# Stick-breaking attention: plain fp32 score products with the two heads interleaved, a new step order, and new query/key buffering

A Trainium2 kernel in Tile, reviewed for correctness before it was run.

## The reference

~~~python
import math
import jax, jax.numpy as jnp
from jax import lax
import numpy as np
D_MODEL = 1024
BATCH = 1
SEQ = 512
DEPTH = 2
S5_WIDTH = D_MODEL // 2
S5_GROUP = 16
S5_GROUPS = S5_WIDTH // S5_GROUP
S5_STATE = 64
DT_MIN = 1e-3
DT_MAX = 1e-1
SB_WIDTH = D_MODEL - S5_WIDTH
SB_HEAD_DIM = 64
SB_HEADS = SB_WIDTH // SB_HEAD_DIM
SB_BLOCK = 128
EVEN_IN = S5_WIDTH + 3 * SB_WIDTH
CONV_WIDTH = D_MODEL
CONV_SIZE = 31
FFN_HIDDEN = 4 * D_MODEL
N_EVEN = (DEPTH + 1) // 2
N_ODD = DEPTH // 2
DEEPNORM_ALPHA = (2 * DEPTH) ** 0.25
DEEPNORM_BETA = (8 * DEPTH) ** -0.25
LN_EPS = 1e-5
kernel_name = "s5_stickbreak_conformer_deepnorm_hybrid"
def layer_norm(x, g, b):
    xf = x.astype(jnp.float32)
    mu = jnp.mean(xf, axis=-1, keepdims=True)
    var = jnp.mean(jnp.square(xf - mu), axis=-1, keepdims=True)
    y = (xf - mu) * lax.rsqrt(var + LN_EPS)
    return (y * g.astype(jnp.float32) + b.astype(jnp.float32)).astype(x.dtype)
def s5_mixer(u, lam_re, lam_im, log_dt, b_re, b_im, c_re, c_im, d, w_glu, b_glu):
    bsz, seq, _ = u.shape
    f32 = jnp.float32
    lam = lax.complex(jnp.minimum(lam_re.astype(f32), -1e-4), lam_im.astype(f32))
    dt = jnp.exp(log_dt.astype(f32))[:, None]
    lam_bar = jnp.exp(lam * dt)
    b_bar = ((lam_bar - 1) / lam)[..., None] * lax.complex(b_re.astype(f32), b_im.astype(f32))
    uf = u.astype(f32)
    ug = uf.reshape(bsz, seq, S5_GROUPS, S5_GROUP).astype(jnp.complex64)
    bu = jnp.einsum('blgp,gnp->blgn', ug, b_bar)
    a = jnp.broadcast_to(lam_bar, bu.shape)
    def combine(left, right):
        a_l, b_l = left
        a_r, b_r = right
        return a_r * a_l, a_r * b_l + b_r
    _, states = lax.associative_scan(combine, (a, bu), axis=1)
    c = lax.complex(c_re.astype(f32), c_im.astype(f32))
    y = jnp.real(jnp.einsum('blgn,gpn->blgp', states, c)).reshape(bsz, seq, S5_WIDTH)
    y = jax.nn.gelu(y + d.astype(f32) * uf).astype(u.dtype)
    h = y @ w_glu + b_glu
    val, gate = jnp.split(h, 2, axis=-1)
    return val * jax.nn.sigmoid(gate)
def stick_breaking_attention(q, k, v):
    bsz, seq, nh, hd = q.shape
    n_blk = seq // SB_BLOCK
    scale = hd ** -0.5
    kf = k.astype(jnp.float32)
    vf = v.astype(jnp.float32)
    key_pos = jnp.arange(seq)
    qb = q.reshape(bsz, n_blk, SB_BLOCK, nh, hd).transpose(1, 0, 2, 3, 4)
    def one_block(args):
        q_blk, blk = args
        q_pos = blk * SB_BLOCK + jnp.arange(SB_BLOCK)
        z = jnp.einsum('bqhd,bkhd->bhqk', q_blk.astype(jnp.float32), kf) * scale
        strict = key_pos[None, :] < q_pos[:, None]
        log_beta = jax.nn.log_sigmoid(z)
        log_keep = jnp.where(strict, jax.nn.log_sigmoid(-z), 0.0)
        after = lax.cumsum(log_keep, axis=3, reverse=True) - log_keep
        weights = jnp.where(strict, jnp.exp(log_beta + after), 0.0)
        return jnp.einsum('bhqk,bkhd->bqhd', weights, vf)
    out = lax.map(one_block, (qb, jnp.arange(n_blk)))
    return out.transpose(1, 0, 2, 3, 4).reshape(bsz, seq, nh * hd).astype(q.dtype)
def conformer_conv(x, w_pw1, b_pw1, w_dw, b_dw, ln_g, ln_b, w_pw2, b_pw2):
    h = x @ w_pw1 + b_pw1
    val, gate = jnp.split(h, 2, axis=-1)
    h = val * jax.nn.sigmoid(gate)
    h = lax.conv_general_dilated(
        h, w_dw[:, None, :], window_strides=(1,), padding=[(CONV_SIZE - 1, 0)],
        dimension_numbers=('NWC', 'WIO', 'NWC'), feature_group_count=CONV_WIDTH) + b_dw
    h = jax.nn.silu(layer_norm(h, ln_g, ln_b))
    return h @ w_pw2 + b_pw2
def sqrelu_mlp(x, w1, b1, w2, b2):
    return jnp.square(jax.nn.relu(x @ w1 + b1)) @ w2 + b2
def setup_inputs(seed: int = 0) -> dict:
    key = jax.random.key(seed)
    keys = jax.random.split(key, 40)
    counter = [0]
    def nk():
        k = keys[counter[0]]
        counter[0] += 1
        return k
    def nrm(shape, scale):
        return scale * jax.random.normal(nk(), shape, jnp.float32)
    D = D_MODEL
    x = nrm((BATCH, SEQ, D), 1.0)
    ln1_g = 1.0 + nrm((DEPTH, D), 0.02)
    ln1_b = nrm((DEPTH, D), 0.01)
    ln2_g = 1.0 + nrm((DEPTH, D), 0.02)
    ln2_b = nrm((DEPTH, D), 0.01)
    ffn_w1 = nrm((DEPTH, D, FFN_HIDDEN), D ** -0.5)
    ffn_b1 = nrm((DEPTH, FFN_HIDDEN), 0.01)
    ffn_w2 = nrm((DEPTH, FFN_HIDDEN, D), FFN_HIDDEN ** -0.5 * DEEPNORM_BETA)
    ffn_b2 = nrm((DEPTH, D), 0.01)
    col_scale = jnp.concatenate([jnp.ones((S5_WIDTH + 2 * SB_WIDTH,), jnp.float32),
                                 jnp.full((SB_WIDTH,), DEEPNORM_BETA, jnp.float32)])
    mix_w_in = nrm((N_EVEN, D, EVEN_IN), D ** -0.5) * col_scale
    mix_b_in = nrm((N_EVEN, EVEN_IN), 0.01)
    s5_lambda_re = -0.5 + nrm((N_EVEN, S5_GROUPS, S5_STATE), 0.01)
    s5_lambda_im = (jnp.pi * jnp.arange(S5_STATE, dtype=jnp.float32)
                    + nrm((N_EVEN, S5_GROUPS, S5_STATE), 0.01))
    s5_log_dt = jax.random.uniform(nk(), (N_EVEN, S5_GROUPS), jnp.float32,
                                   minval=math.log(DT_MIN), maxval=math.log(DT_MAX))
    s5_b_re = nrm((N_EVEN, S5_GROUPS, S5_STATE, S5_GROUP), (2 * S5_GROUP) ** -0.5)
    s5_b_im = nrm((N_EVEN, S5_GROUPS, S5_STATE, S5_GROUP), (2 * S5_GROUP) ** -0.5)
    s5_c_re = nrm((N_EVEN, S5_GROUPS, S5_GROUP, S5_STATE), (2 * S5_STATE) ** -0.5)
    s5_c_im = nrm((N_EVEN, S5_GROUPS, S5_GROUP, S5_STATE), (2 * S5_STATE) ** -0.5)
    s5_d = nrm((N_EVEN, S5_WIDTH), 1.0)
    s5_w_glu = nrm((N_EVEN, S5_WIDTH, 2 * S5_WIDTH), S5_WIDTH ** -0.5)
    s5_b_glu = nrm((N_EVEN, 2 * S5_WIDTH), 0.01)
    mix_w_out = nrm((N_EVEN, S5_WIDTH + SB_WIDTH, D), (S5_WIDTH + SB_WIDTH) ** -0.5 * DEEPNORM_BETA)
    mix_b_out = nrm((N_EVEN, D), 0.01)
    conv_w_pw1 = nrm((N_ODD, D, 2 * CONV_WIDTH), D ** -0.5)
    conv_b_pw1 = nrm((N_ODD, 2 * CONV_WIDTH), 0.01)
    conv_w_dw = nrm((N_ODD, CONV_SIZE, CONV_WIDTH), CONV_SIZE ** -0.5)
    conv_b_dw = nrm((N_ODD, CONV_WIDTH), 0.01)
    conv_ln_g = 1.0 + nrm((N_ODD, CONV_WIDTH), 0.02)
    conv_ln_b = nrm((N_ODD, CONV_WIDTH), 0.01)
    conv_w_pw2 = nrm((N_ODD, CONV_WIDTH, D), CONV_WIDTH ** -0.5 * DEEPNORM_BETA)
    conv_b_pw2 = nrm((N_ODD, D), 0.01)
    return {
        "x": x, "ln1_g": ln1_g, "ln1_b": ln1_b, "ln2_g": ln2_g, "ln2_b": ln2_b,
        "ffn_w1": ffn_w1, "ffn_b1": ffn_b1, "ffn_w2": ffn_w2, "ffn_b2": ffn_b2,
        "mix_w_in": mix_w_in, "mix_b_in": mix_b_in,
        "s5_lambda_re": s5_lambda_re, "s5_lambda_im": s5_lambda_im, "s5_log_dt": s5_log_dt,
        "s5_b_re": s5_b_re, "s5_b_im": s5_b_im, "s5_c_re": s5_c_re, "s5_c_im": s5_c_im,
        "s5_d": s5_d, "s5_w_glu": s5_w_glu, "s5_b_glu": s5_b_glu,
        "mix_w_out": mix_w_out, "mix_b_out": mix_b_out,
        "conv_w_pw1": conv_w_pw1, "conv_b_pw1": conv_b_pw1, "conv_w_dw": conv_w_dw,
        "conv_b_dw": conv_b_dw, "conv_ln_g": conv_ln_g, "conv_ln_b": conv_ln_b,
        "conv_w_pw2": conv_w_pw2, "conv_b_pw2": conv_b_pw2,
    }
def reference(x, ln1_g, ln1_b, ln2_g, ln2_b, ffn_w1, ffn_b1, ffn_w2, ffn_b2,
              mix_w_in, mix_b_in, s5_lambda_re, s5_lambda_im, s5_log_dt,
              s5_b_re, s5_b_im, s5_c_re, s5_c_im, s5_d, s5_w_glu, s5_b_glu,
              mix_w_out, mix_b_out, conv_w_pw1, conv_b_pw1, conv_w_dw, conv_b_dw,
              conv_ln_g, conv_ln_b, conv_w_pw2, conv_b_pw2):
    bsz, seq, _ = x.shape
    for layer in range(DEPTH):
        i = layer // 2
        if layer % 2 == 0:
            h = x @ mix_w_in[i] + mix_b_in[i]
            u, q, k, v = jnp.split(
                h, [S5_WIDTH, S5_WIDTH + SB_WIDTH, S5_WIDTH + 2 * SB_WIDTH], axis=-1)
            s5_out = s5_mixer(u, s5_lambda_re[i], s5_lambda_im[i], s5_log_dt[i],
                              s5_b_re[i], s5_b_im[i], s5_c_re[i], s5_c_im[i],
                              s5_d[i], s5_w_glu[i], s5_b_glu[i])
            head_shape = (bsz, seq, SB_HEADS, SB_HEAD_DIM)
            sb_out = stick_breaking_attention(q.reshape(head_shape), k.reshape(head_shape),
                                              v.reshape(head_shape))
            mix = jnp.concatenate([s5_out, sb_out], axis=-1) @ mix_w_out[i] + mix_b_out[i]
        else:
            mix = conformer_conv(x, conv_w_pw1[i], conv_b_pw1[i], conv_w_dw[i], conv_b_dw[i],
                                 conv_ln_g[i], conv_ln_b[i], conv_w_pw2[i], conv_b_pw2[i])
        x = layer_norm(DEEPNORM_ALPHA * x + mix, ln1_g[layer], ln1_b[layer])
        ffn = sqrelu_mlp(x, ffn_w1[layer], ffn_b1[layer], ffn_w2[layer], ffn_b2[layer])
        x = layer_norm(DEEPNORM_ALPHA * x + ffn, ln2_g[layer], ln2_b[layer])
    return x
_drawn_inputs = setup_inputs
def setup_inputs(seed=0):
    import zlib
    import numpy as np
    out = dict(_drawn_inputs(seed))
    spreads = {}
    factors = {'ln1_b': 3.763,
     'ln2_b': 3.84,
     'ffn_b1': 8.0,
     'ffn_b2': 6.274,
     'mix_b_in': 8.0,
     's5_lambda_re': 64.0,
     's5_lambda_im': 64.0,
     's5_log_dt': 64.0,
     's5_b_re': 64.0,
     's5_b_im': 64.0,
     's5_c_re': 64.0,
     's5_c_im': 64.0,
     's5_b_glu': 38.619,
     'mix_b_out': 7.657,
     'conv_b_pw1': 8.0,
     'conv_b_dw': 8.0,
     'conv_ln_g': 27.418,
     'conv_ln_b': 46.555,
     'conv_b_pw2': 7.878}
    for name, (base, spread) in spreads.items():
        noise = np.random.default_rng([zlib.crc32(name.encode()), seed]).standard_normal(out[name].shape)
        drawn = base * np.exp(spread * noise) if base else spread * noise
        out[name] = __import__('jax').numpy.asarray(drawn.astype(out[name].dtype))
    for name, factor in factors.items():
        out[name] = (out[name] * factor).astype(out[name].dtype)
    return out
~~~

## The kernel before

This version passed the check below.

Parts that the change does not touch are left out, as marked.

~~~python
import math
from contextlib import ExitStack
import concourse.bass as bass
import concourse.tile as tile
from concourse import mybir
from concourse.masks import make_identity
from concourse._compat import with_exitstack
F32 = mybir.dt.float32
F32R = mybir.dt.float32r
I32 = mybir.dt.int32
AF = mybir.ActivationFunctionType
ALU = mybir.AluOpType
PSUM = bass.MemoryType.PSUM
P = 128
T = 512
H = 256
D = 1024
KT = D // P
ALPHA = 4.0 ** 0.25
EPS = 1e-5
MAGIC = 12582912.0
LOG2E = 1.4426950408889634
LN2HI = 0.693359375
LN2LO = -2.12194440e-4
INV2PI = 0.15915494309189535
C1 = 6.28125
C2 = 0.0019350051879882812
C3 = 3.0199159819e-07
TWOPI = 6.2831850
GELU_C = 0.7978845608028654
GELU_A = 0.044715
CONV = 31
PE_TAPS = ((2, 6, 8, 9, 11, 14, 13, 14), (10, 10, 10, 10, 10, 10, 13, 8))
TAIL = "P60 P70 V60 V70 G61 G71 N0 P71 P61 V61 V71 N1".split()
DBUFS = 6
SPLIT_TILES = 2
FFN_BLOCKS = ((8, 8, 8, 8), (8, 8, 6, 4, 6))
LEAD = 6
TOGETHER = {'fl1': 2}
LN_ON_V = "abcd"
KEEP_FROM = 8
AHEAD = (5, 4)
FJ = 3
BEFORE = (1, 3, 1, 2)
ATT = "sC0 sA0 sB0 sB1 wC0 wB0 sC1 wB1 vB sA1 wA0 wC1 vC wA1 vA"
MIX_BUFS = (3, 4, 1, 4, 3)
WARM = 24
QK_BUFS = (1, 1)
TABLES_FIRST = (0, 1, 2, 3)
ORDER = "q0 s0 y0 s1 y1 a0 rows q1 s2 y2 a1 s3 y3 q2 gelu a2 q3 glu a3".split()
class Weights:
    def __init__(self, tc, ahead):
        self.tc, self.nc, self.ahead = tc, tc.nc, ahead
        self.slots, self.units, self.raw, self.urgent, self.fence, self.hold = [], [], None, True, None, False
        self.done, self.got, self.chunk, self.ready, self.kept = 0, 0, {}, {}, {}
    def add_slots(self, pool, n):
        self.slots += [(pool, len(self.slots) + i) for i in range(n)]
    def fetch(self, i):
        key, src, nk, ncol, off, width = self.units[i]
        if key not in self.chunk:
            self.chunk[key] = self.raw.tile([P, nk, width], F32, tag="raw", name=f"raw{i}", bufs=2)
            self.nc.sync.dma_start(self.chunk[key], src)
    def prep_to(self, n):
        if self.urgent:
            with self.tc.high_priority():
                self._prep(n)
        else:
            self._prep(n)
    def _prep(self, n):
        nc = self.nc
        while self.done < min(n, len(self.units)):
            key, src, nk, ncol, off, width = self.units[self.done]
            if key[0] == "split":
                pool, s = self.slots[self.done % len(self.slots)]
                w = tuple(pool.tile([P, nk, ncol], F32R, tag=f"w{x}{s}", name=f"w{x}{self.done}", bufs=1) for x in ("hi", "lo"))
                for x, d in zip(w, self.kept[key[1]]):
                    nc.gpsimd.dma_start(x, d)
                self.ready[self.done] = w
# ... lines 79 to 83 left out
            hi = pool.tile([P, nk, ncol], F32R, tag=f"whi{s}", name=f"whi{self.done}", bufs=1)
            lo = pool.tile([P, nk, ncol], F32R, tag=f"wlo{s}", name=f"wlo{self.done}", bufs=1)
            if key[0] == "q":
                i0 = nc.scalar.mul(hi, raw, 0.125).ins
                i1 = nc.vector.scalar_tensor_tensor(lo, raw, 0.125, hi.bitcast(F32), op0=ALU.mult, op1=ALU.subtract).ins
            else:
                i0 = nc.scalar.copy(hi, raw).ins
                i1 = nc.vector.tensor_sub(lo, raw, hi.bitcast(F32)).ins
            if self.fence:
                self.tc.add_manual_dep(i0, self.fence[0], NOSYNC, reason="behind the layer norm")
                self.tc.add_manual_dep(i1, self.fence[1], NOSYNC, reason="behind the layer norm")
            self.ready[self.done] = (hi, lo)
            self.done += 1
    def keep(self, i):
        w = self.next()
        self.kept[i] = tuple(self.tc.dram_tile([P, *w[0].shape[1:]], F32, name=f"kept{x}{i}") for x in "hl")
        for x, d in zip(w, self.kept[i]):
            self.nc.sync.dma_start(d, x.bitcast(F32))
    def first(self):
        self._prep(1)
        self.got += 1
        return self.ready.pop(0)
    def next(self):
        self.prep_to(self.got + 1 + (0 if self.hold else self.ahead))
        r = self.ready.pop(self.got)
        self.got += 1
# ... lines 110 to 118 left out
SET = {AF.Sin: "trig_and_small", AF.Exp: "natural_log_exp_and_others", AF.Ln: "natural_log_exp_and_others",
       AF.Tanh: "sigmoid_and_others", AF.Sigmoid: "sigmoid_and_others", AF.Silu: "silu_and_others",
       AF.Abs_reciprocal_sqrt: "abs_reciprocal_sqrt_and_small"}
NOSYNC = mybir.DependencyInfo(mybir.DependencyClass.NoSync, mybir.DependencyReason.DATA)
class Act:
    def __init__(self, tc):
        self.tc, self.nc, self.cur, self.load, self.run = tc, tc.nc, None, None, []
    def __call__(self, out, in_, func, **kw):
        want = SET.get(func)
        if want is None:
            return self.nc.scalar.activation(out, in_, func, **kw).ins
        if want != self.cur:
            load = self.nc.scalar.preload_act_table_set(want).ins
            for name in self.run:
                self.tc.add_manual_dep(load, name, NOSYNC, reason="table set")
            self.cur, self.load, self.run = want, load, []
        ins = self.nc.scalar.activation(out, in_, func, **kw).ins
        self.tc.add_manual_dep(ins, self.load.name, NOSYNC, reason="table set")
        self.run.append(ins.name)
@with_exitstack
def kernel_body(ctx: ExitStack, tc: tile.TileContext, a: dict, out: bass.AP):
    nc = tc.nc
    act = Act(tc)
    V, S, G, PE = nc.vector, nc.scalar, nc.gpsimd, nc.tensor
    cst = ctx.enter_context(tc.tile_pool(name="cst", bufs=1))
    pgp = ctx.enter_context(tc.tile_pool(name="pgp", bufs=1))
    def const(shape, name, dt=F32):
        return cst.tile(shape, dt, tag=name, name=name)
    def page(name, dt=F32R):
        return pgp.tile([P, T], dt, tag="pg", name=name, bufs=24)
    X = [const([P, T], f"X{j}") for j in range(KT)]
# ... lines 150 to 170 left out
    PV = const([P, nrow], "PV")
    bq8 = const([P, 4], "bq8")
    PB = const([P, 16], "PB")
    def pv(n, i):
        if n == "mix_b_in":
            return PB[:, i : i + 1]
        return PV[:, vrow[n] + i : vrow[n] + i + 1]
    def split(hi, lo, src):
        i0 = S.copy(hi, src).ins
        i1 = V.tensor_sub(lo, src, hi.bitcast(F32)).ins
        return i0.name, i1.name
    def gemm(ps, w, ksl, xs, c0, c1, start=True, stop=True):
        hi, lo = w
        n = len(xs)
        for k in range(n):
            xh, xl = xs[k]
            for i, (u, v) in enumerate(((hi, xh), (hi, xl), (lo, xh))):
                ins = PE.matmul(ps[:, c0:c1], u[:, k, ksl], v[:, c0:c1], start=start and k == 0 and i == 0,
                                stop=stop and k == n - 1 and i == 2).ins
        return ins
    wpool = ctx.enter_context(tc.tile_pool(name="mw", bufs=1))
    mix = ExitStack()
    mps = mix.enter_context(tc.tile_pool(name="mps", bufs=2, space=PSUM))
    att = mix.enter_context(tc.tile_pool(name="att", bufs=2))
    s5 = mix.enter_context(tc.tile_pool(name="s5", bufs=1))
# ... lines 196 to 203 left out
                units += units_of("glu", w_glu, 0, 4, [256 * j], 256)
                units += units_of("glu", w_glu, 0, 4, [512 + 256 * j], 256)
    units += units_of("mo", w_out, 0, 4, range(0, D, 256), 256)
    def psum(tag, name, bufs):
        return mps.tile([P, T], F32, tag=tag, name=name, bufs=bufs)
    def mm(name):
        return psum("mm", name, MIX_BUFS[0])
    def zz(name):
        return psum("z", name, MIX_BUFS[1])
    def s5ps(name):
        return psum("z", name, MIX_BUFS[1])
    nat = s5.tile([96, P], F32, tag="nat", name="nat")
    V.memset(nat, 0.0)
    brow = s5.tile([16, P], F32, tag="brow", name="brow")
    S.dma_start(nat[0:16, :], a["s5_lambda_re"][0].rearrange("(r g) n -> r (g n)", g=2))
    S.dma_start(nat[16:32, :], a["s5_lambda_im"][0].rearrange("(r g) n -> r (g n)", g=2))
    nsm = s5.tile([96, 34], F32, tag="nsm", name="nsm")
    S.dma_start(nsm[32:48, 0:2], a["s5_log_dt"][0].rearrange("(r g) -> r g", g=2))
    S.dma_start(nsm[64:80, 0:32], a["s5_d"][0].rearrange("(r f) -> r f", f=32))
    S.dma_start(brow, a["mix_b_in"].rearrange("a (r f) -> (a r) f", f=P))
    V.tensor_copy(nat[32:48].rearrange("r (g n) -> r g n", g=2), nsm[32:48, 0:2].unsqueeze(2).broadcast_to([16, 2, 64]))
    V.tensor_copy(nat[64:80].rearrange("r (t f) -> r t f", t=4), nsm[64:80, 0:32].unsqueeze(1).broadcast_to([16, 4, 32]))
    W = Weights(tc, 2)
    W.add_slots(wpool, 3)
    W.raw, W.units = s5, units
    with tc.high_priority():
        W.fetch(0)
    xin = []
    with tc.high_priority():
        for j in range(KT):
            tag, bufs = (("spt", MIX_BUFS[3]), ("wt", MIX_BUFS[4]), ("qh", 1))[(0, 1, 0, 1, 0, 1, 0, 2)[j]]
            xt = att.tile([P, 4, P], F32, tag=tag, name=f"xin{j}", bufs=bufs)
            nc.sync.dma_start(xt, a["x"][0][:, P * j : P * (j + 1)].rearrange("(b p) f -> p b f", p=P))
            xin.append(xt)
    W.fetch(1)
    Braw = s5.tile([P, 2, 16, 16], F32, tag="Braw", name="Braw")
    Craw = [s5.tile([P, 4, P], F32, tag="sp", name=f"Craw{i}", bufs=6) for i in range(2)]
    for i, n in enumerate(("re", "im")):
        nc.sync.dma_start(Braw[:, i], a[f"s5_b_{n}"][0].rearrange("(r g) n q -> (g n) r q", g=2))
        csrc = a[f"s5_c_{n}"][0].rearrange("(i g) p n -> (g p) i n", i=4)
        for h in range(2):
            nc.sync.dma_start(Craw[i][:, :, h * 64 : (h + 1) * 64], csrc)
    warm = psum("av", "warm", MIX_BUFS[2])
    for i in range(WARM):
        ready = PE.transpose(warm[:, :P], ident, ident).ins
    xs, w0, u0 = [], None, mm("u0")
    def u0_part(k, after):
        xh, xl = xs[k]
        for i, (u, v) in enumerate(((w0[0], xh), (w0[0], xl), (w0[1], xh))):
            ins = PE.matmul(u0, u[:, k], v, start=k == 0 and i == 0, stop=k == KT - 1 and i == 2).ins
            tc.add_manual_dep(ins, after, NOSYNC, reason="order of the first products")
            after = ins.name
        return ins
    u0_last = ready
    for j in range(KT):
        ps = (mm if j % 2 else s5ps)(f"xT{j}")
        for b in range(4):
            ins = PE.transpose(ps[:, b * P : (b + 1) * P], xin[j][:, b, :], ident).ins
            if j == 0 or j > 2:
                tc.add_manual_dep(ins, u0_last.name, NOSYNC, reason="order of the first products")
        xh, xl = page(f"x0h{j}"), page(f"x0l{j}")
        with tc.high_priority():
            W.fence = split(xh, xl, ps)
            if j == 0:
                W.fence = None
                w0 = W.first()
        S.copy(X[j], ps)
        xs.append((xh, xl))
        if j > 1:
            u0_last = u0_part(j - 2, ins.name)
        if j == 2:
            parp = zz("parp")
            ins = PE.transpose(parp[:, :96], nat, ident[:96, :96]).ins
            tc.add_manual_dep(ins, u0_last.name, NOSYNC, reason="order of the first products")
            PE.transpose(parp[:, 96:112], brow, ident[:16, :16])
            par = s5.tile([P, 96], F32, tag="par", name="par")
            V.tensor_copy(par, parp[:, :96])
            V.tensor_copy(PB, parp[:, 96:112])
            V.tensor_scalar(bq8, PB[:, 4:8], 0.125, None, op0=ALU.mult)
    for k in (KT - 2, KT - 1):
        u0_last = u0_part(k, u0_last.name)
    W.prep_to(3)
    W.fence = None
    LR, LI, LDT, DD = par[:, 0:16], par[:, 16:32], par[:, 32:48], par[:, 64:80]
    cnt = [0]
    def small(w=16, dt=F32):
        cnt[0] += 1
        return s5.tile([P, w], dt, tag=f"sm{cnt[0]}", name=f"sm{cnt[0]}")
# ... lines 292 to 294 left out
    def tt(o, x, y, op):
        V.tensor_tensor(o, x, y, op=op)
        return o
    def stt(o, x, s, y, op0, op1):
        V.scalar_tensor_tensor(o, x, s, y, op0=op0, op1=op1)
        return o
    def exps(x):
        xc = ts(small(), x, -87.0, 88.0, ALU.max, ALU.min)
        k = ts(small(), xc, LOG2E, MAGIC, ALU.mult, ALU.add)
        ts(k, k, MAGIC, None, ALU.subtract, ALU.bypass)
        r = stt(small(), k, -LN2HI, xc, ALU.mult, ALU.add)
        stt(r, k, -LN2LO, r, ALU.mult, ALU.add)
        s = ts(small(), r, 1.0 / math.factorial(8), None, ALU.mult, ALU.bypass)
        for n in range(7, 0, -1):
            stt(s, s, 1.0 / math.factorial(n), r, ALU.add, ALU.mult)
        ki = ts(small(16, I32), k, 127.0, 8388608.0, ALU.add, ALU.mult)
        p2 = ki.bitcast(F32)
        e = stt(small(), s, 1.0, p2, ALU.add, ALU.mult)
        m = tt(small(), s, p2, ALU.mult)
        em1 = stt(small(), p2, -1.0, m, ALU.add, ALU.add)
        return e, em1
    ts(LR, LR, -1e-4, None, ALU.min, ALU.bypass)
    dt, _ = exps(LDT)
    er, em1 = exps(tt(small(), LR, dt, ALU.mult))
    th = tt(small(), LI, dt, ALU.mult)
    kk = ts(small(), th, INV2PI, MAGIC, ALU.mult, ALU.add)
    ts(kk, kk, MAGIC, None, ALU.subtract, ALU.bypass)
    for c in (C1, C2, C3):
        stt(th, kk, -c, th, ALU.mult, ALU.add)
    sn, cs, ab = small(), small(), small()
    act(sn, th, AF.Sin, scale=0.5)
    act(ab, th, AF.Abs)
    act(cs, ab, AF.Sin, bias=hpi_c, scale=-0.5)
    t1 = tt(small(), er, sn, ALU.mult)
    mi = stt(small(), t1, 2.0, cs, ALU.mult, ALU.mult)
    tt(t1, t1, sn, ALU.mult)
    mr = stt(small(), t1, -2.0, em1, ALU.mult, ALU.add)
    d2, t2 = small(), small()
    tt(d2, LR, LR, ALU.mult)
# ... lines 334 to 342 left out
    tt(t2, mr, LI, ALU.mult)
    tt(ci, ci, t2, ALU.subtract)
    tt(ci, ci, d2, ALU.mult)
    PW = s5.tile([P, 2, 5, 16], F32, tag="PW", name="PW")
    V.memset(PW[:, 0, 0, :], 1.0)
    V.memset(PW[:, 1, 0, :], 0.0)
    ts(PW[:, 0, 1, :], mr, 1.0, None, ALU.add, ALU.bypass)
    V.tensor_copy(PW[:, 1, 1, :], mi)
    def cmul(oR, oI, xR, xI, yR, yI, shape):
        m = [s5.tile(shape, F32, tag=f"cm{len(shape)}{i}", name="cm") for i in range(2)]
# ... lines 353 to 358 left out
    def sub_to(o):
        return lambda x, y: tt(o, x, y, ALU.subtract)
    def add_to(o):
        return lambda x, y: tt(o, x, y, ALU.add)
    for k in (2, 3, 4):
        h = 1 if k < 4 else 2
        cmul(sub_to(PW[:, 0, k, :]), add_to(PW[:, 1, k, :]), PW[:, 0, k - h, :], PW[:, 1, k - h, :],
             PW[:, 0, h, :], PW[:, 1, h, :], [P, 16])
    EE = s5.tile([P, 2, 4, 16], F32, tag="EE", name="EE")
    crb, cib = cr.unsqueeze(1).broadcast_to([P, 4, 16]), ci.unsqueeze(1).broadcast_to([P, 4, 16])
    def rev(o, op):
# ... lines 370 to 372 left out
        return f
    cmul(rev(EE[:, 0], ALU.subtract), rev(EE[:, 1], ALU.add), PW[:, 0, 0:4, :], PW[:, 1, 0:4, :], crb, cib, [P, 4, 16])
    r4, u4, uh, ul = small(), small(), small(), small()
    tt(r4, er, er, ALU.mult)
# ... lines 377 to 383 left out
    cii = s5.tile([P, P], I32, tag="cii", name="cii")
    G.iota(cii, pattern=[[1, P]], base=0, channel_multiplier=0)
    cix = s5.tile([P, P], F32, tag="cix", name="cix")
# ... lines 387 to 389 left out
    def spage(name, tag="sp", bufs=6):
        return s5.tile([P, 4, P], F32, tag=tag, name=name, bufs=bufs)
    tabs = []
    def tables(q):
# ... lines 394 to 398 left out
        ts(fr, fa, MAGIC, MAGIC, ALU.add, ALU.subtract)
        V.tensor_tensor(fa, fa, fr, op=ALU.subtract)
        V.tensor_tensor(fa, fa, fb, op=ALU.add)
        ts(fr, fa, MAGIC, MAGIC, ALU.add, ALU.subtract)
        V.tensor_tensor(fa, fa, fr, op=ALU.subtract)
        tc_, ts_ = spage(f"tc{q}", "tabc", 4), spage(f"ts{q}", "tabs", 4)
        act(ts_, fa, AF.Sin, scale=TWOPI)
        act(fb, fa, AF.Abs)
        act(tc_, fb, AF.Sin, bias=hpi_c, scale=-TWOPI)
        tabs.append((tc_, ts_))
    for q in TABLES_FIRST:
        tables(q)
    Gx = s5.tile([P, 2, 4, 4, 2, 16], F32, tag="Gx", name="Gx")
    Cx = s5.tile([P, 2, 4, 5, 2, 16], F32, tag="Cx", name="Cx")
    Tx = s5.tile([P, 4, P], F32, tag="Tx", name="Tx")
    Sx = s5.tile([P, 2, 4, P], F32, tag="Sx", name="Sx")
    for t_ in (Gx, Cx, Tx, Sx):
        G.memset(t_, 0.0)
    U = s5.tile([P, 16, P], F32, tag="U", name="U")
    vv = []
    def halves(o, op, neg=False):
        def f(x, y):
            for h in range(2):
                hp = slice(h * 64, h * 64 + 64)
                dst = o[hp, :, :, h, :]
                if neg:
                    stt(dst, x[hp], -1.0, y[hp], ALU.mult, op)
                else:
                    tt(dst, x[hp], y[hp], op)
        return f
    def s5_states(q):
        bR, bI = (q4(Braw[:, i], q).unsqueeze(2).broadcast_to([P, 4, 4, 16]) for i in range(2))
        eR, eI = (EE[:, i, :, 4 * q : 4 * q + 4].rearrange("p t r -> p r t").unsqueeze(3).broadcast_to([P, 4, 4, 16])
                  for i in range(2))
        cmul(halves(Gx[:, 0], ALU.subtract), halves(Gx[:, 1], ALU.add), eR, eI, bR, bI, [P, 4, 4, 16])
        cR, cI = (q4(Cd[:, i], q).unsqueeze(2).broadcast_to([P, 4, 5, 16]) for i in range(2))
        pR, pI = (PW[:, i, :, 4 * q : 4 * q + 4].rearrange("p t r -> p r t").unsqueeze(3).broadcast_to([P, 4, 5, 16])
                  for i in range(2))
        cmul(halves(Cx[:, 0], ALU.subtract), halves(Cx[:, 1], ALU.subtract, True), pR, pI, cR, cI, [P, 4, 5, 16])
        gt = []
        for i in range(2):
            gp = s5ps(f"gp{q}{i}")
            for r in range(4):
                PE.transpose(gp[:, r * P : (r + 1) * P], Gx[:, i, r].rearrange("p t g q -> p (t g q)"), ident)
            g_ = spage(f"gt{q}{i}", f"gt{i}", 1)
            S.copy(g_, gp.rearrange("p (r c) -> p r c", r=4))
            gt.append(g_)
        tp = s5ps(f"tp{q}")
        for r in range(4):
            for t in range(4):
                for i in range(2):
                    PE.matmul(tp[32 * t : 32 * t + 32, r * P + 32 * t : (r + 1) * P],
                              Gx[:, i, r, 3].rearrange("p g q -> p (g q)"),
                              Cx[:, i, r, 0 : 4 - t].rearrange("p t g q -> p (t g q)"),
                              start=i == 0, stop=i == 1, tile_position=(0, 32 * t))
        tpv = tp.rearrange("p (r c) -> p r c", r=4)
        for t in range(4):
            pp = slice(32 * t, 32 * t + 32)
            S.copy(Tx[pp, :, 32 * t :], tpv[pp, :, 32 * t :])
        co, si = tabs[q]
        vR, vI = s5ps(f"vR{q}"), s5ps(f"vI{q}")
        for r in range(4):
            PE.matmul(vR[:, r * P : (r + 1) * P], gt[0][:, r], U[:, 4 * q + r], start=True, stop=True)
        for r in range(4):
            PE.matmul(vI[:, r * P : (r + 1) * P], gt[1][:, r], U[:, 4 * q + r], start=True, stop=True)
        vRv, vIv = (x.rearrange("p (r c) -> p r c", r=4) for x in (vR, vI))
        m1, m2, m3, m4 = (spage(f"m{k}{q}") for k in range(4))
# ... lines 466 to 469 left out
        tt(m1, m1, m2, ALU.add)
        tt(m3, m3, m4, ALU.subtract)
        dk = spage(f"dk{q}")
        G.affine_select(dk, q4(r4, q).unsqueeze(2).broadcast_to([P, 4, P]), pattern=[[0, 4], [1, P]],
# ... lines 474 to 481 left out
        tt(n2, m2, si, ALU.mult)
        tt(Sx[:, 0, :, 1:], m1[:, :, : P - 1], n1[:, :, : P - 1], ALU.subtract)
        tt(Sx[:, 1, :, 1:], m3[:, :, : P - 1], n2[:, :, : P - 1], ALU.add)
    def s5_outputs(q):
        yp = s5ps(f"yp{q}")
        for r in range(4):
            o = yp[:, r * P : (r + 1) * P]
            PE.matmul(o, Tx[:, r], U[:, 4 * q + r], start=True, stop=False)
            for i in range(2):
                PE.matmul(o, Cx[:, i, r, 1:5].rearrange("p t g q -> p (t g q)"), Sx[:, i, r], start=False, stop=i == 1)
        for r in range(4):
            stt(U[:, 4 * q + r], U[:, 4 * q + r], DD[:, 4 * q + r : 4 * q + r + 1], yp[:, r * P : (r + 1) * P], ALU.mult, ALU.add)
        vv.append(U[:, 4 * q : 4 * q + 4])
    proj_last = []
    Cd = s5.tile([P, 2, 16, 16], F32, tag="Cd", name="Cd")
    def c_states(last):
        with tc.issue_after(last):
            for i in range(2):
                cp = zz(f"cp{i}")
                for b in range(4):
                    PE.transpose(cp[:, b * P : (b + 1) * P], Craw[i][:, b, :], ident)
                cv = cp.rearrange("p (r g q) -> p r g q", g=2, q=16)
                for h in range(2):
                    hp = slice(h * 64, h * 64 + 64)
                    V.tensor_copy(Cd[hp, i], cv[hp, :, h, :])
    def in_proj(tile_i, name):
        w = W.next()
        ps = mm(name)
        proj_last[:] = [gemm(ps, w, slice(0, P), xs, 0, T)]
        return ps, pv("mix_b_in", tile_i)
    Ud = [tc.dram_tile([P, T], F32, name=f"Ud{j}") for j in range(4)]
    for j in range(4):
        ps, b = in_proj(j, f"u{j}") if j else (u0, pv("mix_b_in", 0))
        if j == 1:
            c_states(proj_last[0])
        up = att.tile([P, T], F32, tag="wt", name=f"ue{j}", bufs=MIX_BUFS[4])
        act(up.rearrange("p (t c) -> p c t", t=4), ps.rearrange("p (c t) -> p c t", t=4), AF.Identity, bias=b)
        nc.sync.dma_start(Ud[j], up)
        for t in range(4):
            nc.sync.dma_start(U[32 * t : 32 * t + 32, 4 * j : 4 * j + 4, :],
                              Ud[j].rearrange("(r f) (t c) -> t f r c", r=4, t=4)[t])
    def rows_to_columns():
        rows = s5.tile([P, 2, P], F32, tag="sp", name="rows", bufs=6)
        G.memset(rows, 0.0)
        for n in vecs:
            src = a[n].rearrange("a (r f) -> (a r) f", f=P)
            r0, m = vrow[n], a[n].shape[0] * a[n].shape[1] // P
            done = 0
            while done < m:
                half, at = divmod(r0 + done, P)
                c = min(m - done, P - at)
                nc.sync.dma_start(rows[at : at + c, half, :], src[done : done + c])
                done += c
        pvp = zz("pvp")
        for i in range(2):
            PE.transpose(pvp[:, i * P : (i + 1) * P], rows[:, i, :], ident)
        V.tensor_copy(PV, pvp[:, :nrow])
    def qkv(p):
        r = []
        for s, n in enumerate("qkv"):
            ps, b = in_proj(4 + 4 * s + p, f"{n}{p}")
            if s == 2:
                t_ = att.tile([P, T], F32, tag=n, name=f"{n}{p}")
                act(t_, ps, AF.Identity, bias=b)
            else:
                b = b if s else bq8[:, p : p + 1]
                t_ = tuple(att.tile([P, T], F32R, tag=n + x, name=f"{n}{x}{p}", bufs=QK_BUFS[s]) for x in "hl")
                act(t_[0], ps, AF.Identity, bias=b)
                stt(t_[1], ps, b, t_[0].bitcast(F32), ALU.add, ALU.subtract)
            r.append(t_)
        return r
    cat = [None] * KT
    def attention(p, q_, k_, v_):
        vps = zz(f"vt{p}")
        for b in range(4):
            PE.transpose(vps[:, b * P : (b + 1) * P], v_[:, b * P : (b + 1) * P], ident)
        vt = att.tile([P, 4, P], F32, tag="vt", name=f"vt{p}")
        S.copy(vt, vps.rearrange("p (b c) -> p b c", b=4))
        av = psum("av", f"av{p}", MIX_BUFS[2])
        groups = {}
        for h in range(2):
            groups[f"A{h}"] = ((h, 0, 0),)
            groups[f"B{h}"] = ((h, 1, 0), (h, 3, 384))
            groups[f"C{h}"] = ((h, 2, 0),)
        at = {(h, kb): (g, o) for g, bl in groups.items() for h, kb, o in bl}
        diag = {"A": slice(0, 1), "B": slice(0, 4, 3), "C": slice(0, 1)}
        zs, sps, ws_, summed = {}, {}, {}, [0, 0]
        def mask(x, g):
            x = x.rearrange("p (b c) -> p b c", c=P)[:, diag[g[0]], :]
            return G.affine_select(x, x, pattern=[[0, x.shape[1]], [1, P]], compare_op=ALU.is_gt, fill=0.0,
                                   base=0, channel_multiplier=-1).ins.name
        def scores(g):
            z = zs[g] = zz(f"z{p}{g}")
            for h, kb, o in groups[g]:
                R = slice(64 * h, 64 * h + 64)
                for i, (u, v) in enumerate(((0, 0), (0, 1), (1, 0))):
                    ins = PE.matmul(z[:, o : o + T - P * kb], k_[u][R, P * kb : P * kb + P], q_[v][R, P * kb :],
                                    start=o == 0 and i == 0, stop=i == 2, skip_group_check=True).ins
                    if o or i:
                        tc.add_manual_dep(ins, opened, NOSYNC, reason="the bank's first product")
                    opened = ins.name
            n = H if g[0] == "C" else T
            z = z[:, :n]
            sp = att.tile([P, T], F32, tag="spt", name=f"sp{p}{g}", bufs=MIX_BUFS[3])[:, :n]
            act(sp, z, AF.Abs)
            act(sp, sp, AF.Exp, scale=-1.0)
            act(sp, sp, AF.Ln, bias=1.0)
            stt(sp, z, 0.0, sp, ALU.max, ALU.add)
            mask(sp, g)
            hi = att.tile([P, n], F32R, tag=f"sh{g[0]}", name=f"sh{p}{g}", bufs=1)
            lo = att.tile([P, n], F32R, tag=f"sl{g[0]}", name=f"sl{p}{g}", bufs=1)
            split(hi, lo, sp)
            sps[g] = (hi, lo)
        def weigh(g):
            for h, kb, o in groups[g]:
                for k2 in range(3, kb - 1, -1):
                    g2, o2 = at[h, k2]
                    n = T - P * k2
                    for i in range(2):
                        PE.matmul(zs[g][:, o + P * (k2 - kb) : o + P * (k2 - kb) + n], tri if k2 == kb else negs,
                                  sps[g2][i][:, o2 : o2 + n], start=False, stop=k2 == kb and i == 1, skip_group_check=True)
            n = H if g[0] == "C" else T
            w_ = att.tile([P, T], F32, tag="wt", name=f"w{p}{g}", bufs=MIX_BUFS[4])[:, :n]
            act(w_, zs[g][:, :n], AF.Exp)
            ws_[g] = w_, mask(w_, g)
        def values(c):
            for (_, kb, o), _ in zip(groups[c + "0"], groups[c + "1"]):
                for h in range(2):
                    R = slice(64 * h, 64 * h + 64)
                    summed[h] += 1
                    ins = PE.matmul(av[R, P * kb :], vt[:, kb, R], ws_[f"{c}{h}"][0][:, o : o + T - P * kb],
                                    start=summed[h] == 1, stop=summed[h] == 4, skip_group_check=True).ins
                    tc.add_manual_dep(ins, ws_[f"{c}{1 - h}"][1], NOSYNC, reason="both heads together")
        for x in ATT.split():
            {"s": scores, "w": weigh, "v": values}[x[0]](x[1:])
        ch, cl = page(f"ch{p}"), page(f"cl{p}")
        split(ch, cl, av)
        cat[4 + p] = (ch, cl)
    ys = []
    def gelu():
        Yd = [tc.dram_tile([P, T], F32, name=f"Yd{j}") for j in range(4)]
        for q in range(4):
# ... lines 624 to 627 left out
            act(g1, g1, AF.Tanh, scale=GELU_C)
            stt(g1, g1, 1.0, vv[q], ALU.add, ALU.mult)
            for t in range(4):
                nc.sync.dma_start(Yd[q].rearrange("(r f) (t c) -> t f r c", r=4, t=4)[t], g1[32 * t : 32 * t + 32])
            yf = att.tile([P, T], F32, tag="wt", name=f"yf{q}", bufs=MIX_BUFS[4])
            nc.sync.dma_start(yf, Yd[q])
            yh, yl = page(f"yh{q}"), page(f"yl{q}")
            act(yh, yf, AF.Copy, scale=0.5)
            stt(yl, yf, 0.5, yh.bitcast(F32), ALU.mult, ALU.subtract)
            ys.append((yh, yl))
    def glu():
        for j in range(2):
            wv, wg = W.next(), W.next()
            for i in range(2):
                m, sl = 2 * j + i, slice(i * P, (i + 1) * P)
                pg_, pv_ = mm(f"gg{m}"), mm(f"gv{m}")
                gemm(pg_, wg, sl, ys, 0, T)
                gemm(pv_, wv, sl, ys, 0, T)
                sg = spage(f"sg{m}").rearrange("p r c -> p (r c)")
                act(sg, pg_, AF.Sigmoid, bias=pv("s5_b_glu", 4 + m))
                o = spage(f"go{m}").rearrange("p r c -> p (r c)")
                stt(sg, pv_, pv("s5_b_glu", m), sg, ALU.add, ALU.mult)
                V.tensor_copy(o.rearrange("p (c t) -> p t c", t=4), sg.rearrange("p (t c) -> p t c", t=4))
                ch, cl = page(f"gh{m}"), page(f"gl{m}")
# ... lines 652 to 654 left out
    for o in ORDER:
# ... lines 656 to 667 left out
        elif o == "gelu":
            gelu()
        else:
            glu()
    def accum(nps, xk, name, ncol, first=True, cols=((0, T),), keep=lambda j: ()):
        nj = ncol // P
        ws = []
        for c0, c1 in cols:
            for j in range(KT):
                if len(ws) <= j // nj:
                    ws.append(W.next())
                ps = nps(f"ac{name}{c0}{j}")
                gemm(ps, ws[j // nj], slice((j % nj) * P, (j % nj + 1) * P), xk, c0, c1)
                x = X[j][:, c0:c1]
                if first:
                    stt(x, x, ALPHA, ps[:, c0:c1], ALU.mult, ALU.add)
                else:
                    tt(x, x, ps[:, c0:c1], ALU.add)
                for k in keep(j):
# ... lines 687 to 689 left out
    wp2 = ctx.enter_context(tc.tile_pool(name="w2", bufs=1))
    hid = ctx.enter_context(tc.tile_pool(name="hid", bufs=1))
    nps_ = ctx.enter_context(tc.tile_pool(name="nps", bufs=6, space=PSUM))
    sps_ = ctx.enter_context(tc.tile_pool(name="stp", bufs=2, space=PSUM))
    HALVES = ((0, H), (H, T))
    PAD = CONV - 1
    def nps(name):
        return nps_.tile([P, T], F32, tag="n", name=name)
    def stp(name):
        return sps_.tile([P, T], F32, tag="st", name=name)
    def hpage(name, dt=F32R, w=T):
        return hid.tile([P, PAD + T + 2], dt, tag="hid", name=name, bufs=16)[:, :w]
    def tmp(name, dt=F32):
        return hid.tile([P, T], dt, tag="tmp", name=name, bufs=8)
# ... lines 704 to 714 left out
    for layer in range(2):
        if layer:
            units += [(("split", i), None, 8, 128, 0, 0) for i in range(24 + LEAD)]
        k0 = 0
        for nb in FFN_BLOCKS[layer]:
            for m in range(k0, k0 + nb, 4):
                units += units_of(f"f1{layer}", a["ffn_w1"][layer], 0, 8, range(max(m, LEAD * layer) * P, min(m + 4, k0 + nb) * P, 128), 256)
                if layer == 0 and m >= KEEP_FROM:
                    keep_at["f", m + 3] = kept[n : n + 2]
                    units += [later[i] for i in kept[n : n + 2]]
                    n += 2
            for j in range(0, KT, 4) if layer == 0 else ():
                units += units_of("f20", a["ffn_w2"][0], k0, nb, range(j * P, (j + 4) * P, 128), 256)
                if k0 + nb < 32:
                    m = 4 if j else 2
                    keep_at["a", k0, j + 3] = kept[n : n + m]
                    units += [later[i] for i in kept[n : n + m]]
                    n += m
            if layer == 0:
                pass
            else:
                for c in (0, 512):
                    for k in range(k0, k0 + nb, 2):
# ... lines 738 to 742 left out
    class LN:
# ... lines 744 to 750 left out
        def colmean(self, srcs, c0, c1, nm, other):
# ... lines 752 to 756 left out
            return ps
        def norm(self, ys, c0, c1, others=(None, None)):
            mu = self.colmean([self.s[c0]], c0, c1, "m", others[0])
            sq = []
# ... lines 761 to 769 left out
            return r
    def rsqrt(r, t_, var):
        act(r, var, AF.Abs_reciprocal_sqrt, bias=eps_c)
        stt(t_, var, EPS, r, ALU.add, ALU.mult)
# ... lines 774 to 789 left out
    class Tail:
        def __init__(self, xk, ln, bias):
            self.xk, self.ln, self.bias, self.done = xk, ln, bias, 0
            self.ws = [W.next() for _ in range(len(xk))]
# ... lines 794 to 809 left out
    class Lead:
# ... lines 811 to 820 left out
        def finish(self):
# ... lines 822 to 831 left out
            return [ps for _, ps in self.held]
    def tail_norm_lead(xk, name, bias, g, b, lead_n, lead_name):
        ln = LN(name)
        t = Tail(xk, ln, bias)
# ... lines 836 to 841 left out
        return xs, lead.finish()
    def ffn1(layer, bi, k0, nb, xs, fps, first=()):
        hs = []
        for i in range(nb):
# ... lines 846 to 867 left out
    wdw = hid.tile([P, KT, CONV], F32, tag="wdw", name="wdw")
    wdh = hid.tile([P, KT, CONV], F32R, tag="wdh", name="wdh")
    wdl = hid.tile([P, KT, CONV], F32, tag="wdl", name="wdl")
# ... lines 871 to 911 left out
    def taps_pe(j, c0=0, c1=T):
# ... lines 913 to 916 left out
        for t in range(n):
            dh = hid.tile([P, P], F32R, tag="dh", name=f"dh{j}{t}", bufs=DBUFS)
            dl = hid.tile([P, P], F32R, tag="dl", name=f"dl{j}{t}", bufs=DBUFS)
# ... lines 920 to 979 left out
    XT = [None] * KT
# ... lines 981 to 1028 left out
    def block(b):
        st = hid.tile([P, 2, 6], F32, tag="bst", name=f"bst{b}", bufs=2)
        mv = hid.tile([P, 4], F32, tag="bmv", name=f"bmv{b}", bufs=2)
# ... lines 1032 to 1052 left out
_INS = ["x", "ln1_g", "ln1_b", "ln2_g", "ln2_b", "ffn_w1", "ffn_b1", "ffn_w2", "ffn_b2", "mix_w_in", "mix_b_in",
# ... lines 1054 to 1056 left out
def kernel(**inputs):
# ... lines 1058 to 1064 left out
    for name in _INS:
        v = _np.ascontiguousarray(inputs[name])
        arrays[f"in_{name}_dram"] = v
        args[name] = nc.dram_tensor(f"in_{name}_dram", v.shape, _mybir.dt.from_np(v.dtype), kind="ExternalInput").ap()
    o = nc.dram_tensor("out_0_dram", (1, 512, 1024), _mybir.dt.float32, kind="ExternalOutput").ap()
# ... lines 1070 to 1074 left out
~~~

## The change

The score products stop using high/low float32r pairs. Queries and keys are kept as single fp32 tiles, so one matmul per block replaces three and the vector-engine split of q and k disappears. The two heads of a pair, which sit on partitions 0–63 and 64–127, are issued in turn so that they can use different halves of the array. The step list `ATT` is rewritten around this, and the freed space gives q and k two buffers each.

~~~diff
--- before.py
+++ after.py
@@ -41,12 +41,13 @@
 KEEP_FROM = 8
 AHEAD = (5, 4)
 FJ = 3
 BEFORE = (1, 3, 1, 2)
-ATT = "sC0 sA0 sB0 sB1 wC0 wB0 sC1 wB1 vB sA1 wA0 wC1 vC wA1 vA"
+ATT = "sC sB wC0 wB0 wC1 sA wB1 vB wA0 vC wA1 vA"
 MIX_BUFS = (3, 4, 1, 4, 3)
 WARM = 24
-QK_BUFS = (1, 1)
+QK_BUFS = (2, 2)
+SP_BUFS = 1
 TABLES_FIRST = (0, 1, 2, 3)
 ORDER = "q0 s0 y0 s1 y1 a0 rows q1 s2 y2 a1 s3 y3 q2 gelu a2 q3 glu a3".split()
 class Weights:
     def __init__(self, tc, ahead):
@@ -230,9 +231,9 @@
         W.fetch(0)
     xin = []
     with tc.high_priority():
         for j in range(KT):
-            tag, bufs = (("spt", MIX_BUFS[3]), ("wt", MIX_BUFS[4]), ("qh", 1))[(0, 1, 0, 1, 0, 1, 0, 2)[j]]
+            tag, bufs = (("spt", MIX_BUFS[3]), ("wt", MIX_BUFS[4]), ("q", 2))[(0, 1, 0, 1, 0, 1, 0, 2)[j]]
             xt = att.tile([P, 4, P], F32, tag=tag, name=f"xin{j}", bufs=bufs)
             nc.sync.dma_start(xt, a["x"][0][:, P * j : P * (j + 1)].rearrange("(b p) f -> p b f", p=P))
             xin.append(xt)
     W.fetch(1)
@@ -539,16 +540,10 @@
     def qkv(p):
         r = []
         for s, n in enumerate("qkv"):
             ps, b = in_proj(4 + 4 * s + p, f"{n}{p}")
-            if s == 2:
-                t_ = att.tile([P, T], F32, tag=n, name=f"{n}{p}")
-                act(t_, ps, AF.Identity, bias=b)
-            else:
-                b = b if s else bq8[:, p : p + 1]
-                t_ = tuple(att.tile([P, T], F32R, tag=n + x, name=f"{n}{x}{p}", bufs=QK_BUFS[s]) for x in "hl")
-                act(t_[0], ps, AF.Identity, bias=b)
-                stt(t_[1], ps, b, t_[0].bitcast(F32), ALU.add, ALU.subtract)
+            t_ = att.tile([P, T], F32, tag=n, name=f"{n}{p}", bufs=2 if s == 2 else QK_BUFS[s])
+            act(t_, ps, AF.Identity, bias=b if s else bq8[:, p : p + 1])
             r.append(t_)
         return r
     cat = [None] * KT
     def attention(p, q_, k_, v_):
@@ -569,28 +564,33 @@
         def mask(x, g):
             x = x.rearrange("p (b c) -> p b c", c=P)[:, diag[g[0]], :]
             return G.affine_select(x, x, pattern=[[0, x.shape[1]], [1, P]], compare_op=ALU.is_gt, fill=0.0,
                                    base=0, channel_multiplier=-1).ins.name
-        def scores(g):
-            z = zs[g] = zz(f"z{p}{g}")
-            for h, kb, o in groups[g]:
-                R = slice(64 * h, 64 * h + 64)
-                for i, (u, v) in enumerate(((0, 0), (0, 1), (1, 0))):
-                    ins = PE.matmul(z[:, o : o + T - P * kb], k_[u][R, P * kb : P * kb + P], q_[v][R, P * kb :],
-                                    start=o == 0 and i == 0, stop=i == 2, skip_group_check=True).ins
-                    if o or i:
-                        tc.add_manual_dep(ins, opened, NOSYNC, reason="the bank's first product")
-                    opened = ins.name
+        def scores(c):
+            for h in range(2):
+                zs[f"{c}{h}"] = zz(f"z{p}{c}{h}")
+            before = None
+            for pair in zip(groups[c + "0"], groups[c + "1"]):
+                for h, kb, o in pair:
+                    R = slice(64 * h, 64 * h + 64)
+                    ins = PE.matmul(zs[f"{c}{h}"][:, o : o + T - P * kb], k_[R, P * kb : P * kb + P], q_[R, P * kb :],
+                                    start=o == 0, stop=True, skip_group_check=True).ins
+                    if before:
+                        tc.add_manual_dep(ins, before, NOSYNC, reason="both heads in turn")
+                    before = ins.name
+            for h in range(2):
+                softened(f"{c}{h}")
+        def softened(g):
             n = H if g[0] == "C" else T
-            z = z[:, :n]
+            z = zs[g][:, :n]
             sp = att.tile([P, T], F32, tag="spt", name=f"sp{p}{g}", bufs=MIX_BUFS[3])[:, :n]
             act(sp, z, AF.Abs)
             act(sp, sp, AF.Exp, scale=-1.0)
             act(sp, sp, AF.Ln, bias=1.0)
             stt(sp, z, 0.0, sp, ALU.max, ALU.add)
             mask(sp, g)
-            hi = att.tile([P, n], F32R, tag=f"sh{g[0]}", name=f"sh{p}{g}", bufs=1)
-            lo = att.tile([P, n], F32R, tag=f"sl{g[0]}", name=f"sl{p}{g}", bufs=1)
+            hi = att.tile([P, n], F32R, tag=f"sh{g[0]}", name=f"sh{p}{g}", bufs=SP_BUFS)
+            lo = att.tile([P, n], F32R, tag=f"sl{g[0]}", name=f"sl{p}{g}", bufs=SP_BUFS)
             split(hi, lo, sp)
             sps[g] = (hi, lo)
         def weigh(g):
             for h, kb, o in groups[g]:
~~~

## The check

The check is the build for the chip, then a run in the instruction-level simulator with its race detector on. The run must end, and the outputs must be finite and agree with the reference within bounds. The ways it can end:

A. it passes
B. a data race: two accesses to the same memory (SBUF, PSUM or DRAM) that nothing orders, a PSUM bank conflict among them
C. a semaphore race: a wait that different increments can meet, or an increment or clear that is not ordered with a wait and can change what the wait sees
D. deadlock or hang: instructions wait on each other for ever, whether the build finds the cycle, the simulator stops, or the run times out
E. NaN or inf turns up in an output or on the way
F. wrong values: finite, but they differ from the reference by more than the check allows
G. a read of memory that was never written or still holds another tile's data, or an access out of bounds
H. the build refuses the kernel: no space, an operand or instruction that the hardware rules do not allow, or a check of the builder such as low-precision accumulation
I. the chip stops the program with an error

## The review, before the run

**Slots of `shX`/`slX` (greatest risk).** `SP_BUFS = 1`, yet `scores("C")` now softens both heads at once. C1's `split` needs C0's slot, and C0 is read until `wA0`, which comes much later in `ATT`. The chain for one pair is:
- Order of `z` (4 slots): vt, C0, C1, B0, B1, A0, A1. vt is freed by its copy, so C0, C1, B0 and B1 fill the four.
- `spt` (4 slots): C0 and B0 are freed by their splits. C1 and B1 hold two while they wait for `shC` and `shB`.
- `wC0` reads C0 and B0 (block 3 lives in B). `wB0` reads the same two. Both run without head 1, and their exps free two `z` slots, which A0 and A1 take.
- A0 and A1 take the two free `spt` slots. `shA` is free, so A0 splits.
- `wA0` reads A0, B0 and C0, all ready. Its matmuls need no `wt` slot. After them C0, B0 and A0 are released, and C1, B1 and A1 split.
- `wt` (4 slots) is written in the order C0, B0, C1, B1, A0, A1. `vB` needs only B0 and B1 and frees two slots for A0 and A1.

No cycle. The old list relied on the same thing: `sB1` came before `wB0` and `wA0` with one `shB` slot, and `wB1` came before `wA0`.

**`wt` and pages around `gelu a2 q3`.** By then x0 holds 16 of 24 pages and ch/cl hold 4, so `yh2` waits for x0, and `yf2`/`yf3` hold two `wt` slots. The x0 pages go free after the v3 product. That product needs `mm` slots (3), freed by the q2, k2 and v2 activations, whose SBUF slots come from pair 0. Nothing there waits for `a2`.

**PSUM start bits.** In group B the product at `o=0` has `start=True` and clears the bank. The product at 384 has `start=False` and overwrites cleared bits. The `before` chain orders B0kb1, B1kb1, B0kb3, B1kb3, so the opener comes first in each bank. B1kb1 needs the fourth `z` slot, which vt has freed. 384+128 = 512 columns are written before `Abs` reads them; C writes and reads 256.

**Two row halves.** The heads write different `z` tiles, hence different banks, so concurrent row tiles do not meet in one bank.

**Later accumulation.** `weigh` still adds with `start=False` on bits set by the scores. Mixing fp32 and float32r products is harmless in an fp32 bank. Reads by `Abs` and `stt` come before these writes through tile dependencies.

**q/k tiles.** `act(t_, ps, AF.Identity, bias=b if s else bq8[...])` keeps the 0.125 on the query bias; the weights are still scaled at `key[0] == "q"`. The old qh, ql, kh and kl were four 2 KiB slots; the new q×2 and k×2 are also four. `xin7` moves to tag "q" with matching bufs and size. q1 takes its slot after the transposes, and q2 takes q0's after pair 0.

**Step names.** `sC` calls `scores("C")`. Every `weigh` finds its `sps` keys: sB comes before wC0, and sA before wA0.

**Table sets.** Abs has no entry in the kernel's `SET`; Exp and Ln share one set. The reorder adds no table switch.

**fp32 operands.** Widths up to 512 in fp32 are already used by `values`. K=64 at partition 64 was used with float32r. Its fp32 form is new here, but no known rule forbids it.

**Numerics.** Plain fp32 is at least as exact as the three-term split.

The least trust belongs to the single `shC`/`shB` slot: the build must schedule A0's work on ScalarE past C1's blocked copy.

A 0.80, B 0.02, C 0.01, D 0.09, E 0.01, F 0.02, G 0.01, H 0.04, I 0.00

Forecast: A

## The result

The version deadlocked.

~~~text
DeadlockException: Deadlock detected!
Tile w0B1_1133 (needed by I-1134, InstActivation from kernel.py::136) is waiting for a slot of tag 'wt' of pool 'att' (bufs=3); all of that tag's slots are held by w0B0_1091, w0C0_1080, w0C1_1098.
Tile q3_2033 (needed by I-2034, InstActivation from kernel.py::130) is waiting for a slot of tag 'q' of pool 'att' (bufs=2); all of that tag's slots are held by q1_1221, q2_1712.
Tile k3_2066 (needed by I-2067, InstActivation from kernel.py::130) is waiting for a slot of tag 'k' of pool 'att' (bufs=2); all of that tag's slots are held by k1_1254, k2_1745.
Tile z1C1_1418 (needed by I-1420, InstMatmult from kernel.py::575) is waiting for a slot of tag 'z' of pool 'mps' (bufs=4); all of that tag's slots are held by z0A0_1101, z0A1_1102, z0B1_1051, z1C0_1417.
Tile whi19_2109 (needed by I-2111, InstTensorCopy from kernel.py::91) is waiting for a slot of tag 'whi1' of pool 'mw' (bufs=1); all of that tag's slots are held by whi16_2037.
Tile raw21_2190 (needed by I-2191, InstDMACopy from kernel.py::63) is waiting for a slot of tag 'raw' of pool 's5' (bufs=2); all of that tag's slots are held by raw19_2107, raw20_2184.
Tile whi20_2186 (needed by I-2188, InstTensorCopy from kernel.py::91) is waiting for a slot of tag 'whi2' of pool 'mw' (bufs=1); all of that tag's slots are held by whi17_2070.
If the tiles on a line above must be live at the same time, raise bufs= for their tag or give some of them another tag.
  line 1070, in kernel: with _tile.TileContext(nc) as tc:
~~~

## The repair

A later version passed the same check. Against the failing version:

~~~diff
--- before.py
+++ after.py
@@ -36,23 +36,23 @@
 SPLIT_TILES = 2
 FFN_BLOCKS = ((8, 8, 8, 8), (8, 8, 6, 4, 6))
 LEAD = 6
 TOGETHER = {'fl1': 2}
 LN_ON_V = "abcd"
 KEEP_FROM = 8
 AHEAD = (5, 4)
 FJ = 3
 BEFORE = (1, 3, 1, 2)
-ATT = "sC sB wC0 wB0 wC1 sA wB1 vB wA0 vC wA1 vA"
-MIX_BUFS = (3, 4, 1, 4, 3)
+ATT = "sC sB wC0 wC1 vC wB0 sA wB1 vB wA0 wA1 vA"
+MIX_BUFS = (3, 4, 1, 3, 3)
 WARM = 24
-QK_BUFS = (2, 2)
-SP_BUFS = 1
+QK_BUFS = (1, 1)
+SP_BUFS = {"A": 1, "B": 2, "C": 2}
 TABLES_FIRST = (0, 1, 2, 3)
 ORDER = "q0 s0 y0 s1 y1 a0 rows q1 s2 y2 a1 s3 y3 q2 gelu a2 q3 glu a3".split()
 class Weights:
     def __init__(self, tc, ahead):
         self.tc, self.nc, self.ahead = tc, tc.nc, ahead
         self.slots, self.units, self.raw, self.urgent, self.fence, self.hold = [], [], None, True, None, False
         self.done, self.got, self.chunk, self.ready, self.kept = 0, 0, {}, {}, {}
     def add_slots(self, pool, n):
         self.slots += [(pool, len(self.slots) + i) for i in range(n)]
@@ -226,19 +226,19 @@
     V.tensor_copy(nat[64:80].rearrange("r (t f) -> r t f", t=4), nsm[64:80, 0:32].unsqueeze(1).broadcast_to([16, 4, 32]))
     W = Weights(tc, 2)
     W.add_slots(wpool, 3)
     W.raw, W.units = s5, units
     with tc.high_priority():
         W.fetch(0)
     xin = []
     with tc.high_priority():
         for j in range(KT):
-            tag, bufs = (("spt", MIX_BUFS[3]), ("wt", MIX_BUFS[4]), ("q", 2))[(0, 1, 0, 1, 0, 1, 0, 2)[j]]
+            tag, bufs = (("spt", MIX_BUFS[3]), ("wt", MIX_BUFS[4]), ("q", 1))[(0, 1, 0, 1, 0, 1, 0, 2)[j]]
             xt = att.tile([P, 4, P], F32, tag=tag, name=f"xin{j}", bufs=bufs)
             nc.sync.dma_start(xt, a["x"][0][:, P * j : P * (j + 1)].rearrange("(b p) f -> p b f", p=P))
             xin.append(xt)
     W.fetch(1)
     Braw = s5.tile([P, 2, 16, 16], F32, tag="Braw", name="Braw")
     Craw = [s5.tile([P, 4, P], F32, tag="sp", name=f"Craw{i}", bufs=6) for i in range(2)]
     for i, n in enumerate(("re", "im")):
         nc.sync.dma_start(Braw[:, i], a[f"s5_b_{n}"][0].rearrange("(r g) n q -> (g n) r q", g=2))
         csrc = a[f"s5_c_{n}"][0].rearrange("(i g) p n -> (g p) i n", i=4)
@@ -582,20 +582,20 @@
         def softened(g):
             n = H if g[0] == "C" else T
             z = zs[g][:, :n]
             sp = att.tile([P, T], F32, tag="spt", name=f"sp{p}{g}", bufs=MIX_BUFS[3])[:, :n]
             act(sp, z, AF.Abs)
             act(sp, sp, AF.Exp, scale=-1.0)
             act(sp, sp, AF.Ln, bias=1.0)
             stt(sp, z, 0.0, sp, ALU.max, ALU.add)
             mask(sp, g)
-            hi = att.tile([P, n], F32R, tag=f"sh{g[0]}", name=f"sh{p}{g}", bufs=SP_BUFS)
-            lo = att.tile([P, n], F32R, tag=f"sl{g[0]}", name=f"sl{p}{g}", bufs=SP_BUFS)
+            hi = att.tile([P, n], F32R, tag=f"sh{g[0]}", name=f"sh{p}{g}", bufs=SP_BUFS[g[0]])
+            lo = att.tile([P, n], F32R, tag=f"sl{g[0]}", name=f"sl{p}{g}", bufs=SP_BUFS[g[0]])
             split(hi, lo, sp)
             sps[g] = (hi, lo)
         def weigh(g):
             for h, kb, o in groups[g]:
                 for k2 in range(3, kb - 1, -1):
                     g2, o2 = at[h, k2]
                     n = T - P * k2
                     for i in range(2):
                         PE.matmul(zs[g][:, o + P * (k2 - kb) : o + P * (k2 - kb) + n], tri if k2 == kb else negs,
~~~

## Which parts matter

Each of these was run through the same check:

- only the part of the repair at lines 45 to 49 (from `ATT = "sC sB wC0 wB0 wC1 sA wB1 vB wA0 vC wA1 vA"`) of the failing version: was refused by the build ("AssertionError: In a pool, same tags must have the same bufs, align_bytes and offset, but bufs 1 != 2 or align_bytes 32 != 32 or offset None != None for q /   line 1071, in kernel: kernel_body(tc, args, o) /   line 657, in kernel_body: hq[o[1]] = qkv(int(o[1]))")
- only the part of the repair at lines 235 to 235 (from `tag, bufs = (("spt", MIX_BUFS[3]), ("wt", MIX_BUFS[4]), ("q", 2))[(0, `) of the failing version: was refused by the build ("AssertionError: In a pool, same tags must have the same bufs, align_bytes and offset, but bufs 2 != 1 or align_bytes 32 != 32 or offset None != None for q /   line 1071, in kernel: kernel_body(tc, args, o) /   line 657, in kernel_body: hq[o[1]] = qkv(int(o[1]))")
- the repair without its part at lines 45 to 49 (from `ATT = "sC sB wC0 wB0 wC1 sA wB1 vB wA0 vC wA1 vA"`) of the failing version: was refused by the build ("AssertionError: In a pool, same tags must have the same bufs, align_bytes and offset, but bufs 2 != 1 or align_bytes 32 != 32 or offset None != None for q /   line 1071, in kernel: kernel_body(tc, args, o) /   line 657, in kernel_body: hq[o[1]] = qkv(int(o[1]))")
- the repair without its part at lines 235 to 235 (from `tag, bufs = (("spt", MIX_BUFS[3]), ("wt", MIX_BUFS[4]), ("q", 2))[(0, `) of the failing version: was refused by the build ("AssertionError: In a pool, same tags must have the same bufs, align_bytes and offset, but bufs 1 != 2 or align_bytes 32 != 32 or offset None != None for q /   line 1071, in kernel: kernel_body(tc, args, o) /   line 657, in kernel_body: hq[o[1]] = qkv(int(o[1]))")

## Why

**The slot count.** The exp of `weigh` writes into tag `wt`: `w_ = att.tile([P, T], F32, tag="wt", name=f"w{p}{g}", bufs=MIX_BUFS[4])[:, :n]`. `MIX_BUFS = (3, 4, 1, 4, 3)`, so `MIX_BUFS[4]` is 3, as the tool confirms ("of pool 'att' (bufs=3)").

**The order.** The failing list is `ATT = "sC sB wC0 wB0 wC1 sA wB1 vB wA0 vC wA1 vA"`. In code order pair 0's `wt` tiles in `attention` are first written as C0, B0, C1, then B1. The first three take all three slots, and `w0B1` is the waiter. All three holders come before it in code:
- After its mask, `w0B0` is read only by `vB`. `vB` stands after `wB1`. It reads `w0B1`, and each of its products carries a manual dependency on the other head's mask: `tc.add_manual_dep(ins, ws_[f"{c}{1 - h}"][1], ...)`.
- After their masks, `w0C0` and `w0C1` are read only by `vC`, which stands after `vB`. Both accumulate into the one tile `av`. B writes columns 128–511 and 384–511, C writes 256–511, so the C products overlap the B products and stay behind them.

So `w0B1` waits for a release by `vB` or `vC`, `vC` waits for `vB`, and `vB` waits for `w0B1`.

The old list fitted three slots. C0, B0 and B1 fill them, and `vB` frees two. A0 and C1 refill them, `vC` frees two, and A1 follows.

**The other tool lines.** `z0B1` waits for the blocked exp itself. `z0A0` and `z0A1` wait for `w0A0` and `w0A1`, which follow `w0B1` in the tag. With `z1C0` they fill `z`, so `z1C1` waits. Pair 1's scores then keep `q1` and `k1`, so `q3` and `k3` wait. The weight tiles (`whi19`, `whi20`, `raw21`) fit projections stalled behind these, though the unit list is not fully printed. No line names `shC`, `shB` or `spt`. `w0C1` did get its slot, so the single `sh` slots did not stop pair 0 there.

**The repair.** `ATT = "sC sB wC0 wC1 vC wB0 sA wB1 vB wA0 wA1 vA"` removes the cycle. Each pair of exps is followed by its own `values` before the next group needs more room. B0 takes the third slot, and B1 takes one freed by `vC`. `vC` is now the first to sum into `av` and needs no `wt` tile of B. The `start` flag follows by itself from `summed`. This is a cure, not a silenced check.

The rest trades space. `QK_BUFS` going to `(1, 1)` drops two tiles of 2 KiB per partition, and `spt` going from 4 to 3 drops one, 6 KiB in all. The second slots of `shB` and `slB` (2 KiB each) and of `shC` and `slC` (1 KiB each) take 6 KiB. These slots also let head 1 of groups B and C split without waiting for `wA0`. The change of `xin7` to `("q", 1)` only keeps tag `q` consistent.

**What is not settled.** All four partial runs were refused because tag `q` had two values of `bufs`. They show that `QK_BUFS` and the `xin` line must change together, and nothing about the deadlock. The smallest candidate for a repair is the `ATT` line alone (not run). Whether it suffices with `SP_BUFS = 1` is open, since `wC1` would then need `wA0`'s products to run ahead of it. Four `wt` slots with the failing order would also break this cycle on paper (not run). Whether the space allows that is not shown. The edge from `vB` to `vC` is read from the code; the tool does not print it.

## On a chip

The build stops while it hands out slots, so no program exists for a chip to run. If waits with this cycle were emitted, the engines would wait for ever; the Trainium skill's page "Debugging Trainium Hangs" lists an unsatisfiable set of dependencies or semaphore waits as a cause of hangs.

## The review in hindsight

The step that went wrong is "`wt` (4 slots) is written in the order C0, B0, C1, B1, A0, A1." The order is right and the count is not. `MIX_BUFS = (3, 4, 1, 4, 3)` stands in the diff's context, and the `wt` tile says `bufs=MIX_BUFS[4]`, which is 3; the 4 belongs to `spt`, `MIX_BUFS[3]`.

With three slots the same trace stops at B1. The next sentence, "`vB` needs only B0 and B1 and frees two slots for A0 and A1", then names the cycle, because `vB` needs the very tile that cannot be placed. One more look at `av` would have shown that `vC` cannot run ahead to free C0 and C1.

The review put its least trust on the single `shC`/`shB` slot, and gave D a chance of 0.09. The tool has no line for those tags, and the review's trace of how C1 gets past C0 agrees with `w0C1` holding a slot.

## What to carry to other kernels

When a step list is reordered, recount the live tiles of every tag the steps write, and read each tag's `bufs` from the expression on its own `tile` call. Where several readers accumulate into one PSUM tile, treat their order as fixed: a later group's tiles are not released until the earlier group has been summed. For each tile that must wait for a slot, check that some holder of that tag can be released without the waiting tile.
